# A change to a kernel

A Trainium2 kernel in raw Bass. Each change is traced through the code before it is run; then its result is given, and at the end why.

## The inputs

From the reference program:

~~~python
D_MODEL = 1024
BATCH = 1
SEQ = 512
DEPTH = 1
GRID_W = 64
CTX_LEN = 256
N_HEADS = 16
Q_RANK = 256
KV_RANK = 128
NOPE_DIM = 64
ROPE_DIM = 32
V_DIM = 64
ROPE_THETA = 10000.0
Q_BLOCK = 128
ATTN_SCALE = (NOPE_DIM + ROPE_DIM) ** -0.5
CONV_CH = D_MODEL
CONV_WIDTH = 31
CONV_HALF = CONV_WIDTH // 2
P_HEADS = 8
N_KEYS = 128
N_EXPERTS = N_KEYS * N_KEYS
P_DK = 256
P_TOPK = 16
P_CHUNK = 128
EPS = 1e-6
OFF_Q = 0
OFF_KV = Q_RANK
OFF_CONV = Q_RANK + KV_RANK + ROPE_DIM
OFF_GATE = OFF_CONV + 2 * CONV_CH
N_IN = OFF_GATE + 2 * D_MODEL
DEPTH_2 = 2
N_MIXERS = 2
N_A = (DEPTH_2 + 1) // 2
N_B = DEPTH_2 // 2
A_HEADS = 16
A_QK_DIM = 64
A_V_DIM = 64
A_KV_RANK = 256
IDX_HEADS = 8
IDX_DIM = 64
TOPK_MAX = 256
A_SPLITS = [A_HEADS * A_QK_DIM,
            A_HEADS * A_QK_DIM + A_KV_RANK,
            A_HEADS * A_QK_DIM + A_KV_RANK + IDX_HEADS * IDX_DIM,
            A_HEADS * A_QK_DIM + A_KV_RANK + IDX_HEADS * IDX_DIM + IDX_DIM]
A_IN = A_SPLITS[-1] + IDX_HEADS
def setup_inputs(seed=0):
    out = dict(first_inputs(seed))
    for name, value in second_inputs(seed + 1).items():
        if name != "x":
            out[name + "_2"] = value
    return out
def setup_inputs(seed=0):
    import zlib
    import numpy as np
    out = dict(_drawn_inputs(seed))
    spreads = {}
    factors = {'ctx': 3.555,
     'norm1_g': 5.769,
     'q_norm_g': 8.0,
     'kv_norm_g': 8.0,
     'conv_b': 6.969,
     'conv_ln_g': 5.741,
     'conv_ln_b': 8.0,
     'ada_b_2': 3.517,
     'a_kv_norm_2': 8.0,
     'b_subln_2': 8.0}
    for name, (base, spread) in spreads.items():
        noise = np.random.default_rng([zlib.crc32(name.encode()), seed]).standard_normal(out[name].shape)
        drawn = base * np.exp(spread * noise) if base else spread * noise
        out[name] = __import__('jax').numpy.asarray(drawn.astype(out[name].dtype))
    for name, factor in factors.items():
        out[name] = (out[name] * factor).astype(out[name].dtype)
    return out
~~~

## The kernel

This version passes the check below. Parts that the changes do not touch are left out, as marked.

~~~python
from contextlib import ExitStack
import numpy as np
import concourse.bass as bass
from concourse import mybir
F32 = mybir.dt.float32
F32R = mybir.dt.float32r
U32 = mybir.dt.uint32
ACT = mybir.ActivationFunctionType
ALU = mybir.AluOpType
AX = mybir.AxisListType
P = 128
D = 1024
KC = D // P
T = 512
TC = 256
TB = T // P
KEYS = T + TC
HEADS = 16
PAIRS = HEADS // 2
NOPE, ROPE, VD = 64, 32, 64
QK = NOPE + ROPE
CONV_W = 31
# ... lines 23 to 34 stand in the diff
FF = 4096
EPS1, EPS2 = 1e-6, 1e-5
# ... lines 37 to 45 left out
GRID_W = 64
RING = 4
# ... lines 48 to 58 left out
R_UP = R_PQ + 10
R_G = R_UP + 5
R_UV = R_G + GI + 1
R_D = R_UV + 13
R_DSA_IN = R_D + 32
R_DSA = R_DSA_IN + 2
R_AWO = R_DSA + 4
R_MLP1 = R_AWO + 2
R_DIFF = R_MLP1 + 16
R_BWO = R_DIFF + 6
# ... lines 69 to 83 stand in the diff
                  ("q_norm_g", 2), ("kv_norm_g", 1), ("conv_w", 8 * CONV_W), ("conv_b", 8),
                  ("conv_ln_g", 8), ("conv_ln_b", 8), ("final_g", 8), ("ln_g", 32), ("ln_b", 32),
                  ("a_kv_norm", 2), ("b_subln", 1)]:
    _cols[_name] = _at
# ... lines 88 to 99 stand in the diff
        base = (nc.sbuf_base + 127) // 128 * 128
        def at(kb, name, shape, dt=F32):
            return nc.alloc_sbuf_tensor_at(name, shape, dt, offset=base + int(kb * 1024))
# ... lines 103 to 108 left out
        RH = at(72, "RH", [P, KC, T], F32R)
        RL = at(88, "RL", [P, KC, T], F32R)
# ... lines 111 to 116 left out
        ident = at(122.5, "ident", [P, P])
        ones = at(123, "ones", [P, P])
        MOD = at(123.5, "MOD", [P, MOD_UP, 2])
        MODX = at(123.625, "MODX", [P, MODX_N])
        MOD2 = MODX[:, 32:MODX_N]
# ... lines 122 to 129 left out
        S = 125.5
# ... lines 131 to 171 left out
        E = [at(S + 76 + 2 * m, f"E{m}", [P, TB, PEER_H, TOPK]) for m in range(3)]
        crow = at(S + 76, "crow", [P, D])
        sc_sb = [at(S + 32 + 2 * g, f"sc_sb{g}", [P, TB, NK]) for g in range(16)]
        act_out = [at(104 + 2 * c, f"act_out{c}", [P, ND]) for c in range(RING)]
        Gs = [at(S + 16 * j, f"Gs{j}", [P, P, 32]) for j in range(2)]
# ... lines 177 to 197 stand in the diff
        ident_r = at(104, "ident_r", [P, P], F32R)
        kvT = at(S + 14, "kvT", [P, 2, T])
# ... lines 200 to 227 left out
        ps = ctx.enter_context(nc.psum_tensor("ps", [P, 8, T], F32))
        psf = ps[:].rearrange("p b t -> p (b t)")
        def bank(b, n=T):
            return psf[:, b * T:b * T + n]
        def col(name, k=0, n=1):
            c = _cols[name] + k
            return pk[:, c:c + n]
# ... lines 235 to 237 left out
        hi_done, lo_done, unit_done = sem("hi_done"), sem("lo_done"), sem("unit_done")
# ... lines 239 to 243 left out
        crow_in, crow_done = sem("crow_in"), sem("crow_done")
# ... lines 245 to 265 left out
        e_tp, hot_done, g_mm, g_evac = sem("e_tp"), sem("hot_done"), sem("g_mm"), sem("g_evac")
        g_out = [sem(f"g_out{j}") for j in range(2)]
        gl_in = [sem(f"gl_in{j}") for j in range(2)]
        up_free = sem("up_free")
        act_saved = [sem(f"act_saved{x}") for x in range(2)]
        act_back = [sem(f"act_back{j}") for j in range(2)]
        w_done, wh_done, wl_done = sem("w_done"), sem("wh_done"), sem("wl_done")
# ... lines 273 to 308 left out
        def hi_ahead(act, r, j):
            split_hi(act, *ahead(r, j))
        def lo_ahead(dve, r, j):
            split_lo(dve, *ahead(r, j))
# ... lines 313 to 321 left out
        def slab(h, l, lo=0, n=8):
# ... lines 323 to 339 left out
        def act_squares(act, tl, src, n, w, ready=None):
# ... lines 341 to 354 left out
        def pe_sums(pe, tl, n, w, b=4):
            for k in range(n):
                pe_sum(pe, tl, k, n, w, b)
        def pe_sum(pe, tl, k, n, w, b=4, other=False):
# ... lines 359 to 378 left out
        def act_root(act, tl, n, w, e, b=4):
# ... lines 380 to 385 left out
        def dve_rinv(dve, tl, w, inv=rinv):
# ... lines 387 to 390 left out
        def dve_scale(dve, tl, src, k, w, inv=rinv):
# ... lines 392 to 401 left out
        def dve_scaled(dve, tl, src, n, w, hi=None, lo=None, inv=rinv):
# ... lines 403 to 408 left out
        def act_affine(act, tl, n, w, func, a, b, hi=None, dst=None, k0=0):
# ... lines 410 to 427 left out
        def pe_mean(pe, tl, src, k, made=False, b=5):
# ... lines 429 to 431 left out
            mm = nc.tensor.matmul(bank(b), ones[:], src(k), start=(k == 0), stop=(k == KC - 1))
            if k == KC - 1:
                mm.then_inc(sums_done, 1)
                tl["mean"] += 1
        def dve_centre(dve, tl, src, b=5):
# ... lines 437 to 451 left out
        def pe_dense8(pe, r0, pairs, tl, heads):
            made = tl["made"]
            pe_pair(pe, r0, 0, pairs, lambda k: pe.wait_ge(heads, k + 1))
            for n in range(2, 8):
                if n >= 4:
                    pe.wait_ge(x_made, made + n - 3)
                pe_unit(pe, r0 + n // 4, n % 4, n % 4, pairs).then_inc(unit_done, 1)
# ... lines 459 to 464 stand in the diff
                sp.wait_ge(lo_done, RING * r + j + 1 - RING)
                sp.dma_start(raw[j][:].rearrange("p a b -> p (a b)"),
                             w_all[r * RING + j]).then_inc(landed[j], 16)
            sp.dma_start(pk[:], pack).then_inc(consts_in, 16)
            sp.dma_start(X[:], x_t).then_inc(x_in, 16)
            for q in range(4):
                sp.dma_start(mod_up[q][:].rearrange("p a x -> p (a x)"), w_mods[q]).then_inc(up_in[q], 16)
            for j in range(RING):
                sp.dma_start(raw[j][:].rearrange("p a b -> p (a b)"), w_all[j]).then_inc(landed[j], 16)
                if j == 1:
                    sp.dma_start(CX[:], ctx_t).then_inc(ctx_in, 16)
            sp.dma_start(trig_sb[:], trig).then_inc(trig_in, 16)
            sp.dma_start(trig2[:], trig_q).then_inc(trig_in, 16)
            def modulation(n, slot):
                sp.wait_ge(modx_used, n - 1)
                sp.dma_start(mod_in[slot][:], w_modr[n]).then_inc(mod_landed[slot], 16)
            for x in range(2):
                sp.dma_start(mod_in[x][:], w_modr[x]).then_inc(mod_landed[x], 16)
            for j in range(RING):
                weights(1, j)
            sp.wait_ge(norm_lo, 2 * KC)
            sp.dma_start(crow[:], bass.AP(c_rows.tensor, 0, [[0, P], [1, D]])).then_inc(crow_in, 16)
# ... lines 487 to 493 left out
            with sp.Fori(R_MLA + 4, R_UV) as r:
                for j in range(RING):
                    weights(r, j)
            for j in range(RING):
                weights(R_UV, j)
            for x in range(2):
# ... lines 500 to 527 stand in the diff
                sp.wait_ge(norm_f, NORM_TILES - KC + k + 1)
                sp.dma_start(out[:, k, :], X[:, k, :]).then_inc(out_done, 16)
            sp.wait_ge(out_done, 16 * KC)
        @block.gpsimd
        def _(pool):
# ... lines 533 to 540 left out
                   allow_small_or_imprecise_dtypes=True).then_inc(iota_made, 1)
# ... lines 542 to 575 stand in the diff
                g.affine_select(out=blk, in_=blk, compare_op=ALU.is_ge, fill=LOWEST, base=0,
                                pattern=[[-1, P]], channel_multiplier=1).then_inc(ix_masked, 1)
            pool.wait_ge(bias_out, 16)
            for a in range(2):
                if a:
                    pool.wait_ge(unit_done, RING * R_DIFF)
# ... lines 582 to 589 left out
        def act_root_table(act):
            nc.scalar.activation(lam[:, 6:7], eps[:, 0:1], ACT.Sqrt)
# ... lines 592 to 612 left out
        def act_sources(act):
            sc, A = nc.scalar, att[0]
            def flipped(p):
# ... lines 616 to 618 left out
                sc.activation(Va[p][:].rearrange("p c k -> p (c k)"), bank(2 + p % 2), ACT.Copy).then_inc(A["vr"], 1)
# ... lines 620 to 663 left out
        def act_diff(act):
# ... lines 665 to 703 left out
            def head_out(p):
# ... lines 705 to 708 left out
                sc.activation(f_sb[0][:], t_sb[0][:], ACT.Copy, scale=lam[:, 5:6]).then_inc(A["ort"], 1)
# ... lines 710 to 717 left out
            for p in range(PAIRS):
                u, more = TB * p, p + 1 < PAIRS
# ... lines 720 to 749 left out
        def act_mlp(act, tl, a, r0):
            sc, L = nc.scalar, mlp
            for i in range(2):
                for n in range(16):
                    r, j = r0 + i * 8 + n // 4, n % 4
                    hi_ahead(act, r, j)
# ... lines 756 to 761 stand in the diff
                    hi_ahead(act, r0 + i * 8 + 4 + n // 4, n % 4)
        @block.scalar
        def _(act):
# ... lines 765 to 786 left out
            for j in range(2):
                act.wait_ge(unit_done, j + 1)
                sc.activation(cqT[:, j, :], bank(j), ACT.Copy).then_inc(in_evac_a, 1)
# ... lines 790 to 932 left out
            def scores_out(g):
                act.wait_ge(sc_done, g + 1)
                sc.activation(sc_sb[g][:].rearrange("p b k -> p (b k)"), bank(6 + g % 2),
                              ACT.Copy).then_inc(sc_evac, 1)
            def queries_out(i, r):
                for j in range(RING):
# ... lines 939 to 943 left out
                    sc.activation(qs[g % 2][:], bank(4 + g % 2), ACT.Copy).then_inc(q_ready, 1)
                    if g:
                        scores_out(g - 1)
            def act_early(r, n, c, split=True):
                if split:
                    hi_ahead(act, r, c)
                act.wait_ge(unit_done, RING * r + c + 1)
                act.wait_ge(act_saved[c % 2], 32 * n + 16 * (c // 2))
                sc.activation(act_out[c][:], bank(c, ND), ACT.Gelu).then_inc(up_free, 1)
                act.wait_ge(up_free, RING * n + c + 1 + RING)
                act.dma_start(act_dram[n, :, c, :], act_out[c][:]).then_inc(act_saved[c % 2], 16)
# ... lines 955 to 973 left out
            for m in range(3):
                act.wait_ge(e_tp, m + 1)
                sc.activation(ET[m][:], bank(4 + m), ACT.Copy)
            act.drain().then_inc(e_tp, 1)
# ... lines 978 to 1002 stand in the diff
            def pair_weight(n):
                act.wait_ge(dot_done, n + 1)
                sc.activation(pair_a[:, n % 4:n % 4 + 1], pair_s[:, n:n + 1], ACT.Gelu).then_inc(pair_ready, 1)
# ... lines 1006 to 1028 stand in the diff
            act_root(act, tl, KC, T, 0)
            act_affine(act, tl, KC, T, ACT.Identity, lambda k: gain[:, k, 0:1],
                       lambda k: MOD2[:, k:k + 1], hi=rhk)
            act.dma_start(hotz[:], bias_hot).then_inc(bias_tables, 16)
            act.dma_start(relb[0:BUCKETS, :], rel_bias).then_inc(bias_tables, 16)
            for n in range(8):
                hi_ahead(act, R_DSA_IN + n // 4, n % 4)
                act.wait_ge(unit_done, RING * R_DSA_IN + n + 1)
                dst = kvT[:, n, :] if n < 2 else iqT[:, n - 2, :] if n < 6 else ikT[:] if n == 6 else None
                if dst is not None:
                    sc.activation(dst, bank(n), ACT.Copy).then_inc(ix_evac, 1)
# ... lines 1040 to 1046 left out
            sc.activation(brow[:], psf[0:HEADS, 6 * T:6 * T + BIAS_Z], ACT.Copy).then_inc(bias_ev, 1)
# ... lines 1048 to 1066 left out
            act.dma_start(lb_sb[:], bass.AP(b_lambda.tensor, 0, [[0, P], [1, 256]])).then_inc(lam_in, 16)
# ... lines 1068 to 1073 left out
        def dve_mod(dve, slot, times, at_col, row=crow):
            dve.wait_ge(mod_landed[slot], 16 * times)
            nc.vector.scalar_tensor_tensor(mod_in[slot][:], mod_in[slot][:], 1.0, row[:], ALU.mult, ALU.mult,
                                           accum_out=at_col).then_inc(modx_used, 1)
        def dve_retrieve(dve, tl):
# ... lines 1079 to 1175 left out
            dve.drain()
            v.tensor_tensor(bv, bv, zsum[:].unsqueeze(2).to_broadcast([P, TB * PEER_H, TOPK]), ALU.mult)
# ... lines 1178 to 1190 stand in the diff
        def dve_residual_norm(dve, tl, r0, layer, which):
            v = nc.vector
            g0 = 48 * layer + 16
            v.tensor_scalar(gain[:, :, 1], MOD2[:, g0:g0 + 8], 1.0, None, ALU.add)
            dve.drain()
            for n in range(8):
                lo_ahead(dve, r0 + n // 4, n % 4)
                dve.wait_ge(unit_done, RING * r0 + n + 1)
                v.scalar_tensor_tensor(X[:, n, :], bank(n % 4), gain[:, n, 1:2], X[:, n, :], ALU.mult,
                                       ALU.add).then_inc(x_made, 1)
# ... lines 1201 to 1266 left out
        def dve_diff(dve):
# ... lines 1268 to 1301 left out
            for p in range(PAIRS):
                u, more = TB * p, p + 1 < PAIRS
# ... lines 1304 to 1327 left out
        def dve_mlp(dve, tl, a, r0):
            v, L = nc.vector, mlp
# ... lines 1330 to 1338 stand in the diff
                    v.tensor_tensor(f_sb[n % 2][:], t_sb[n % 2][:], t_sb[n % 2][:],
                                    ALU.mult).then_inc(L["sq"], 1)
                    dve.wait_ge(L["hh"], 32 * a + 16 * i + n + 1)
                    v.tensor_tensor(HL[:, n, :], f_sb[n % 2][:], HH[:, n, :].bitcast(F32),
# ... lines 1343 to 1348 stand in the diff
                        if i == 0:
                            v.tensor_copy(Y2[:, d, :], bank(4 + d % 4)).then_inc(L["acc"], 1)
                        else:
                            v.tensor_tensor(Y2[:, d, :], Y2[:, d, :], bank(4 + d % 4), ALU.add).then_inc(L["acc"], 1)
                            dve.drain()
# ... lines 1354 to 1359 stand in the diff
            v = nc.vector
# ... lines 1361 to 1462 left out
            def rotated(p, b):
# ... lines 1464 to 1467 left out
                for m in range(2):
                    rows = slice(ROPE * m, ROPE * m + ROPE)
# ... lines 1470 to 1494 left out
            for t in range(BLOCKS):
                p, n = t // 8, t % 8
                more = p + 1 < PAIRS
# ... lines 1498 to 1544 left out
            for n in range(8):
# ... lines 1546 to 1553 left out
                v.tensor_tensor(Mg[:, n, :], Mg[:, n, :], f_sb[0][:], ALU.add).then_inc(pw_evac, 1)
# ... lines 1555 to 1558 left out
            for n in range(8):
                lo_ahead(dve, R_OUT + n // 4, n % 4)
                dve.wait_ge(unit_done, RING * R_OUT + n + 1)
                v.scalar_tensor_tensor(X[:, n, :], bank(n % 4), MODX[:, n:n + 1], X[:, n, :],
                                       ALU.mult, ALU.add).then_inc(out_evac, 1)
# ... lines 1564 to 1567 left out
            dve.wait_ge(e_tp, 4)
# ... lines 1569 to 1576 stand in the diff
                        v.tensor_scalar(A1[s % 4][:, x, :], iota[:], ET[0][:, bass.ds(i * 64 + t, 1)],
                                        ET[2][:, bass.ds(i * 64 + t, 1)], ALU.is_equal, ALU.mult)
                    e2 = ET[1][:, bass.ds(i * 64 + 8 * s, 8)].unsqueeze(2).to_broadcast([P, 8, P])
# ... lines 1580 to 1590 stand in the diff
                    dve.wait_ge(act_back[par], 16 * loaded)
                if not (isinstance(q, int) and RING * q + c < 2):
                    dve.wait_ge(wl_done, RING * q + c - 1)
                gl = GL[par][:, :, 32 * c:32 * c + 32]
                v.tensor_tensor(wf[c % 2][:].rearrange("p (b t) -> p b t", b=GB),
                                act_in[par][:, c, :].rearrange("p (b t) -> p b t", b=GB), gl,
                                ALU.mult).then_inc(w_done, 1)
            def weigh_low(q, par, c):
# ... lines 1599 to 1659 stand in the diff
                v.scalar_tensor_tensor(X[:, k, :], bank(k), MODX[:, 24 + k:25 + k], X[:, k, :],
                                       ALU.mult, ALU.add).then_inc(x_made, 1)
            v.tensor_tensor(MOD2[:, 0:48], MOD2[:, 0:48], col("ada_b", 0, 48), ALU.add)
# ... lines 1663 to 1669 left out
            for k in range(KC):
                v.scalar_tensor_tensor(X[:, k, :], X[:, k, :], gain[:, k, 1:2], rinv[:],
# ... lines 1672 to 1680 stand in the diff
            for k in range(2):
                dve_scale(dve, tl, lambda x: kvT[:, x, :], k, T)
            for b in range(1, TB):
# ... lines 1684 to 1687 left out
                for h in range(IDX_H):
# ... lines 1689 to 1693 left out
                    else:
                        v.scalar_tensor_tensor(score[b][:, 0:w], sq[n % 2][:, 0:w], IW[:, b, h:h + 1],
                                               score[b][:, 0:w], ALU.mult, ALU.add).then_inc(ix_add, 1)
# ... lines 1697 to 1722 left out
            v.tensor_reduce(lam[:, 0:2], ss[0][:, 0:128].rearrange("p (a b) -> p a b", a=2), AX.X,
                            ALU.add).then_inc(lam_exp, 1)
# ... lines 1725 to 1761 left out
        def pe_selected(pe):
            A, mm = att[0], nc.tensor.matmul
            def scores(u):
# ... lines 1765 to 1774 left out
                for m in range(2):
                    rows = slice(64 * m, 64 * m + 64)
# ... lines 1777 to 1792 left out
            def values(p, g):
# ... lines 1794 to 1796 left out
                for c in range(2 * g + 2):
                    lo, hi = max(c, 2 * g) * P, (2 * g + 2) * P
                    for m in range(2):
                        rows = slice(64 * m, 64 * m + 64)
# ... lines 1801 to 1813 left out
        def pe_diff(pe, tl):
            A, mm = att[1], nc.tensor.matmul
# ... lines 1816 to 1843 left out
            def scores(u):
# ... lines 1845 to 1851 left out
                for m in range(2):
                    rows = slice(64 * m, 64 * m + 64)
# ... lines 1854 to 1883 left out
            for p in range(PAIRS):
                u, more = TB * p, p + 1 < PAIRS
# ... lines 1886 to 1932 left out
        def _(pe):
            tl = Tally()
            mm = nc.tensor.matmul
# ... lines 1936 to 2120 left out
            def up_one(r, n, c):
                pe.wait_ge(up_free, RING * n + c + 1)
                pe.wait_ge(lo_done, RING * r + c + 1)
                product(c, range(8), bank(c, ND), dense).then_inc(unit_done, 1)
# ... lines 2125 to 2127 left out
            def down(q, par, first=False, last=False):
                for c in range(RING):
                    pe.wait_ge(wl_done, RING * q + c + 1)
                    pe.wait_ge(lo_done, RING * (q + R_D) + c + 1)
                    for d in (4, 5, 6, 7, 0, 1, 2, 3):
                        if first and c == 0 and d < RING:
                            pe.wait_ge(up_free, RING * CHUNK_ROUNDS + d + 1)
# ... lines 2135 to 2152 left out
            for m in range(3):
                for b in range(TB):
                    ins = nc.tensor.transpose(bank(4 + m)[:, b * P:(b + 1) * P],
                                              E[m][:, b].rearrange("p h k -> p (h k)"), ident[:])
                ins.then_inc(e_tp, 1)
# ... lines 2158 to 2165 stand in the diff
                        k = 4 * (s % 2) + x
                        ins = mm(bank(4 + s % 4)[:, x * P:(x + 1) * P], A1[s // 2 % 4][:, k, :],
                                 B1[s // 2 % 4][:, k, :], start=True, stop=True)
# ... lines 2169 to 2180 stand in the diff
            down(0, 0, True)
            down(1, 1)
            with pe.Fori(1, CHUNK_ROUNDS // 2 - 1) as i:
                for x in range(2):
                    down(2 * i + x, x)
            down(CHUNK_ROUNDS - 2, 0)
# ... lines 2187 to 2193 stand in the diff
            pe_fresh(pe, tl, R_DSA_IN, 0, main)
            for n in range(2, 8):
                if n == 4:
                    pe.wait_ge(root_done, tl["root"])
                pe_unit(pe, R_DSA_IN + n // 4, n % 4, n, main).then_inc(unit_done, 1)
# ... lines 2199 to 2232 left out
def rope_tables():
    rows = T // GRID_W
# ... lines 2235 to 2253 left out
def kernel(**inputs):
# ... lines 2255 to 2318 left out
    cs = [a["c"].reshape(8, P), a["c_ctx"].reshape(8, P), a["c_2"].reshape(8, P), a["c_2"].reshape(8, P)]
# ... lines 2320 to 2344 left out
~~~

## The check

Each version is built for the chip and then run in the instruction-level simulator with its race detector on. The run must end, and the outputs must be finite and agree with the reference within bounds. A version can fail by a data race, a semaphore race, a deadlock, NaN or inf, wrong values, a read of memory that it has not written, or a refusal by the build. The simulator fills memory that was never written with NaN and refuses most reads of bytes that still belong to an earlier tile.

## Change 1, to the kernel above

~~~diff
--- before.py
+++ after.py
@@ -23,12 +23,10 @@
 HALF_W = CONV_W // 2
 PEER_H, TOPK, NK = 8, 16, 128
 WIDE, LONG = 4 * TOPK, (TOPK - 4) * 4
-NS = 64
+NS, NA, NB = 96, 64, 32
 ND = T - NS
-PARTS = P // NS
-PER = NS // 32
 GB = ND // 32
-GI = ND // 64
+GI = (GB + 1) // 2
 NORM_TILES = 78
 IDX_H = 8
 SEL = 128
@@ -69,15 +67,13 @@
 R_MLP2 = R_BWO + 2
 ROUNDS = R_MLP2 + 16
 CHUNK_ROUNDS = NK // RING
-DOT_AT = (0, 2)
-ACC_AT = (1, 3)
 EARLY = 12 + GI
 LATE = CHUNK_ROUNDS - EARLY
-MOD_ROUNDS = 18
 LAST_ORDER = (4, 0, 1, 2, 3, 5, 6, 7)
 MOD_UP = 16
 MODX_N = 32 + 96
 MLA_MODS = 32
+UP_MODS = 48
 _cols = {}
 _at = 0
 for _name, _n in [("c", 8 * 4), ("b_mod", 48), ("ada_b", 96), ("norm1_g", 8), ("norm2_g", 8),
@@ -88,12 +84,16 @@
     _at += _n
 PACK = _at
 BIAS_Z = 640
+LATE_DOT = {k * RING * LATE // NB: k for k in range(NB)}
+DOWN_DOT = {4 + k * 116 // NA: NB + k for k in range(NA)}
+DOT_TIME = {**{k: u - RING * LATE for u, k in LATE_DOT.items()}, **{k: v for v, k in DOWN_DOT.items()}}
 def build(nc, w_all, w_mods, w_modr, c_rows, x_t, ctx_t, pack, trig, trig_q, sub_keys, rel_bias, bias_hot, b_lambda, w_uv, out):
     gates_dram = nc.dram_tensor("gates_scratch", [16, P, T], F32).ap()
     peer_gate_dram = nc.dram_tensor("peer_gate_scratch", [GB, P, P * 32], F32).ap()
     act_dram = nc.dram_tensor("act_scratch", [CHUNK_ROUNDS, P, RING, ND], F32).ap()
     bias_row_dram = nc.dram_tensor("bias_row_scratch", [HEADS, P, BIAS_Z], F32)
     bias_rows = bias_row_dram.ap()
+    crow_dram = nc.dram_tensor("crow_scratch", [1, D], F32)
     with ExitStack() as ctx:
         def sem(name):
             return ctx.enter_context(nc.semaphore(name))
@@ -177,21 +177,24 @@
         A1 = [at(S + 32 + 4 * j, f"A1_{j}", [P, 8, P]) for j in range(4)]
         B1 = [at(S + 48 + 4 * j, f"B1_{j}", [P, 8, P]) for j in range(4)]
         ET = [at(S + 70 + 2 * m, f"ET{m}", [P, T]) for m in range(3)]
-        act_in = [at(S + 7 * j, f"act_in{j}", [P, RING, ND]) for j in range(2)]
-        GL = [at(S + 14 + 7 * j, f"GL{j}", [P, GB, P]) for j in range(2)]
-        WH = [at(S + 28 + 7 * j, f"WH{j}", [P, RING, ND], F32R) for j in range(2)]
-        WL = [at(S + 42 + 7 * j, f"WL{j}", [P, RING, ND], F32R) for j in range(2)]
-        UV = [at(kb, f"UV{j}", [P, 2 * D]) for j, kb in enumerate((S + 56, 112, 104))]
+        act_in = [at(S + 6.5 * j, f"act_in{j}", [P, RING, ND]) for j in range(2)]
+        GL = [at(S + 13 + 6.5 * j, f"GL{j}", [P, GB, P]) for j in range(2)]
+        WH = [at(S + 26 + 13 * j, f"WH{j}", [P, RING, ND], F32R) for j in range(2)]
+        WL = [at(S + 32.5 + 13 * j, f"WL{j}", [P, RING, ND], F32R) for j in range(2)]
+        UV = [at(kb, f"UV{j}", [P, 2 * D]) for j, kb in enumerate((S + 52, 112, S + 40, 104))]
+        xrow = [at(kb, f"xrow{j}", [P, D]) for j, kb in enumerate((S + 70, S + 48))]
+        Y = [at(kb, f"Y{j}", [P, D]) for j, kb in enumerate((S + 66, S + 74))]
+        crow2 = at(S + 78, "crow2", [P, D])
+        crow3 = at(108, "crow3", [P, D])
         pair_i = at(S + 64, "pair_i", [P, NS], U32)
-        pair_g = at(S + 64 + NS / 256, "pair_g", [P, NS])
-        pair_s = at(S + 64 + NS / 128, "pair_s", [P, NS])
-        pair_w = at(S + 64 + 3 * NS / 256, "pair_w", [P, NS])
+        pair_g = at(S + 64.375, "pair_g", [P, NS])
+        pair_s = at(S + 64.75, "pair_s", [P, NS])
+        pair_w = at(S + 65.125, "pair_w", [P, NS])
+        fold = [at(S + 65.5, "fold0", [P, NA]), at(S + 65.75, "fold1", [P, NB])]
         pair_a = psum_row
-        fold = at(S + 65, "fold", [P, NS])
-        wf = [at(S + 65.5 + 1.75 * j, f"wf{j}", [P, ND]) for j in range(2)]
-        Y = at(S + 69, "Y", [P, D])
-        xrow = at(S + 73, "xrow", [P, D])
-        crow2 = at(S + 77, "crow2", [P, D])
+        wf = [at(S + 60 + 1.625 * j, f"wf{j}", [P, ND]) for j in range(2)]
+        def uv_slot(k):
+            return 3 if k >= NB and k % 3 == 2 else k % 3
         KVH = at(S, "KVH", [P, 2, T], F32R)
         KVL = at(S + 4, "KVL", [P, 2, T], F32R)
         M = [None] + [at(S + 8 + 2 * b, f"M{b + 1}", [P, T], F32R) for b in range(3)]
@@ -459,6 +462,8 @@
                 pe_mean(pe, tl, xk, n - 2, made=True)
             pe_mean(pe, tl, xk, 6, made=True)
             pe_mean(pe, tl, xk, 7, made=True)
+        def mlp_mod(u):
+            return u % 32 >= 16 or 8 <= u < 16 or u > 32 and u % 2 == 1
         @block.sync
         def _(sp):
             def weights(r, j):
@@ -500,28 +505,31 @@
                 modulation(MLA_MODS + x, x)
             for u in range(3):
                 weights(R_UV + 1, u)
-            with sp.Fori(0, LATE) as i:
+            with sp.Fori(0, UP_MODS // RING - 1) as i:
                 for c in range(RING):
                     weights(i + (R_UV + 1 + (c + 3) // RING), (c + 3) % RING)
                     modulation(i * 4 + (MLA_MODS + 2 + c), c % 2)
-            with sp.Fori(0, MOD_ROUNDS) as q:
-                weights(q + (R_D + 1), 3)
-                modulation(q * 2 + (MLA_MODS + 4 * LATE + 2), 0)
-                weights(q + (R_D + 2), 0)
-                weights(q + (R_D + 2), 1)
-                modulation(q * 2 + (MLA_MODS + 4 * LATE + 3), 1)
-                weights(q + (R_D + 2), 2)
-            weights(R_D + MOD_ROUNDS + 1, 3)
-            with sp.Fori(R_D + MOD_ROUNDS + 2, R_DSA_IN) as r:
+            for c in range(RING):
+                weights(R_UV + UP_MODS // RING + (c + 3) // RING, (c + 3) % RING)
+                if c < 2:
+                    modulation(MLA_MODS + UP_MODS - 2 + c, c)
+            weights(R_UV + UP_MODS // RING + 1, 3)
+            with sp.Fori(R_UV + UP_MODS // RING + 2, R_MLP1 + 1) as r:
                 for j in range(RING):
                     weights(r, j)
-            for u in range(3 * RING + 1):
-                weights(R_DSA_IN + u // RING, u % RING)
-                if u >= 7:
-                    modulation(MODX_N - 13 + u, (u - 7) % 2)
-            for j in range(1, RING):
-                weights(R_DSA_IN + 3, j)
-            with sp.Fori(R_DSA_IN + 4, ROUNDS + 1) as r:
+            for j in range(3):
+                weights(R_MLP1 + 1, j)
+            sp.wait_ge(unit_done, RING * R_MLP1)
+            for x in range(2):
+                modulation(MLA_MODS + UP_MODS + x, x)
+            n = MLA_MODS + UP_MODS + 2
+            for u in range(64):
+                weights(R_MLP1 + (u + 7) // RING, (u + 7) % RING)
+                if mlp_mod(u) and n < MODX_N:
+                    modulation(n, n % 2)
+                    n += 1
+            weights(R_DIFF + 1, 3)
+            with sp.Fori(R_DIFF + 2, ROUNDS + 1) as r:
                 for j in range(RING):
                     weights(r, j)
             for k in range(KC):
@@ -542,34 +550,45 @@
             pool.drain()
             g.affine_select(out=ident[:], in_=ident[:], compare_op=ALU.not_equal, fill=1.0, base=0,
                             pattern=[[-1, P]], channel_multiplier=1).then_inc(consts_made, 1)
-            with pool.Fori(0, GI) as i:
+            with pool.Fori(0, GI - 1) as i:
                 for b in range(2):
                     pool.wait_ge(g_evac, 16 * i + 8 * b + 8)
                     pool.dma_start(peer_gate_dram[i * 2 + b],
                                    Gs[b][:].rearrange("p e t -> p (e t)")).then_inc(g_out[b], 16)
-            for b in range(2):
-                pool.wait_ge(g_out[b], 16 * GI)
+            pool.wait_ge(g_evac, 16 * GI - 8)
+            pool.dma_start(peer_gate_dram[GB - 1], Gs[0][:].rearrange("p e t -> p (e t)")).then_inc(g_out[0], 16)
+            pool.wait_ge(g_out[0], 16 * GI)
+            pool.wait_ge(g_out[1], 16 * (GI - 1))
             def gather(n):
-                if n == 2:
+                if n == NB:
                     for x in range(2):
                         pool.wait_ge(act_saved[x], 32 * CHUNK_ROUNDS)
                 if n >= 3:
                     pool.wait_ge(acc_done, n - 2)
-                g.indirect_dma_start(UV[n % 3][:], None, w_uv,
+                g.indirect_dma_start(UV[uv_slot(n)][:], None, w_uv,
                                      bass.IndirectOffsetOnAxis(ap=pair_i[:, n:n + 1], axis=0)).then_inc(uv_in[n % 3], 16)
             gd = peer_gate_dram.rearrange("b p (r x) -> p b r x", x=P)
+            def chunk_in(q):
+                if q >= 2:
+                    pool.wait_ge(w_done, RING * (q - 1))
+                pool.dma_start(GL[q % 2][:], gd[:, :, q, :]).then_inc(gl_in[q % 2], 16)
+                for x in range(2):
+                    pool.wait_ge(act_saved[x], 32 * (q + 1))
+                pool.dma_start(act_in[q % 2][:], act_dram[q]).then_inc(act_back[q % 2], 16)
             for n in range(2):
                 gather(n)
-            for q in range(CHUNK_ROUNDS + 1):
+            chunk_in(0)
+            chunk_in(1)
+            n = 2
+            for q in range(2, CHUNK_ROUNDS + 1):
+                while n < NS and DOT_TIME[n - 3 if n >= 3 else 0] + 1 < RING * (q - 2):
+                    gather(n)
+                    n += 1
                 if q < CHUNK_ROUNDS:
-                    if q >= 2:
-                        pool.wait_ge(w_done, RING * (q - 1))
-                    pool.dma_start(GL[q % 2][:], gd[:, :, q, :]).then_inc(gl_in[q % 2], 16)
-                    for x in range(2):
-                        pool.wait_ge(act_saved[x], 32 * (q + 1))
-                    pool.dma_start(act_in[q % 2][:], act_dram[q]).then_inc(act_back[q % 2], 16)
-                for n in range(max(PER * (q - 1) + 2, 2), min(PER * q + 2, NS)):
-                    gather(n)
+                    chunk_in(q)
+            while n < NS:
+                gather(n)
+                n += 1
             for b in range(1, TB):
                 pool.wait_ge(ix_scored, b)
                 blk = score[b][:, b * P:(b + 1) * P]
@@ -756,6 +775,9 @@
                     act.wait_ge(unit_done, RING * r + j + 1)
                     act.wait_ge(L["sq"], 32 * a + 16 * i + max(n - 1, 0))
                     sc.activation(t_sb[n % 2][:], bank(j), ACT.Relu).then_inc(L["free"], 1)
+                    if (a, i, n) == (0, 0, 2):
+                        act.wait_ge(crow_in, 48)
+                        act.dma_start(crow3[:], bass.AP(crow_dram, 0, [[0, P], [1, D]])).then_inc(crow_in, 16)
                     act.wait_ge(L["sq"], 32 * a + 16 * i + n + 1)
                     sc.activation(HH[:, n, :], f_sb[n % 2][:], ACT.Copy).then_inc(L["hh"], 1)
                 for n in range(16):
@@ -978,25 +1000,29 @@
             act.dma_start(crow2[:], bass.AP(c_rows.tensor, D, [[0, P], [1, D]])).then_inc(crow_in, 16)
             for c in range(2, RING):
                 act_early(R_UP + 4, 10, c)
-            with act.Fori(0, GI) as i:
+            def act_gates(i, b):
+                act.wait_ge(g_out[b], 16 * i)
+                for s in range(8):
+                    if s % 4 == 0:
+                        hi_ahead(act, i + R_G, 2 * b + s // 4)
+                    act.wait_ge(g_mm, 16 * i + 8 * b + s + 9)
+                    sc.activation(Gs[b][:, :, 4 * s:4 * s + 4],
+                                  bank(4 + s % 4).rearrange("p (t e) -> p e t", t=4),
+                                  ACT.Copy).then_inc(g_evac, 1)
+                    if s % 4 == 3:
+                        act_early(i + R_G, i + 11, 2 * b + s // 4, False)
+            with act.Fori(0, GI - 1) as i:
                 for b in range(2):
-                    act.wait_ge(g_out[b], 16 * i)
-                    for s in range(8):
-                        if s % 4 == 0:
-                            hi_ahead(act, i + R_G, 2 * b + s // 4)
-                        act.wait_ge(g_mm, 16 * i + 8 * b + s + 9)
-                        sc.activation(Gs[b][:, :, 4 * s:4 * s + 4],
-                                      bank(4 + s % 4).rearrange("p (t e) -> p e t", t=4),
-                                      ACT.Copy).then_inc(g_evac, 1)
-                        if s % 4 == 3:
-                            act_early(i + R_G, i + 11, 2 * b + s // 4, False)
+                    act_gates(i, b)
+            act_gates(GI - 1, 0)
+            for c in range(2, RING):
+                act_early(R_G + GI - 1, EARLY - 2, c)
             for c in range(RING):
                 act_early(R_G + GI, EARLY - 1, c)
             act.wait_ge(crow_in, 32)
             sc.activation(crow2[:], crow2[:], ACT.Silu).then_inc(crow_done, 1)
-            with act.Fori(0, LATE - 1) as i:
-                for c in range(RING):
-                    act_early(i + R_UV, i + EARLY, c)
+            act.wait_ge(crow_done, 2)
+            act.dma_start(crow_dram.ap(), crow2[0:1, :]).then_inc(crow_in, 16)
             def act_w(q, par, c):
                 act.wait_ge(w_done, RING * q + c + 1)
                 sc.activation(WH[par][:, c, :], wf[c % 2][:], ACT.Copy).then_inc(wh_done, 1)
@@ -1006,23 +1032,25 @@
                 act.wait_ge(pair_ready, 2 * n + 1)
                 sc.activation(pair_w[:, n:n + 1], pair_a[:, n % 4:n % 4 + 1], ACT.Copy,
                               scale=pair_g[:, n:n + 1]).then_inc(pair_ready, 1)
-            def act_down(q, par, more=True):
+            def act_down(q, par):
                 for c in range(RING):
                     hi_ahead(act, q + R_D, c)
-                    if more and c % 2 == 0:
+                    if q + 1 < CHUNK_ROUNDS and c % 2 == 0:
                         act_w(q + 1, 1 - par, c)
                         act_w(q + 1, 1 - par, c + 1)
-                    if more and c in DOT_AT:
-                        pair_weight(PER * (q + 1) + DOT_AT.index(c))
-            for c in range(RING):
-                act_early(R_D - 1, CHUNK_ROUNDS - 1, c)
-                act_w(0, 0, c)
-                if c in DOT_AT:
-                    pair_weight(DOT_AT.index(c))
-            for q in range(CHUNK_ROUNDS - 1):
+                    if RING * q + c in DOWN_DOT:
+                        pair_weight(DOWN_DOT[RING * q + c])
+            for i in range(LATE):
+                for c in range(RING):
+                    act_early(R_UV + i, EARLY + i, c)
+                    if i == LATE - 1:
+                        act_w(0, 0, c)
+                    if RING * i + c in LATE_DOT:
+                        pair_weight(LATE_DOT[RING * i + c])
+            for q in range(CHUNK_ROUNDS):
+                if q == CHUNK_ROUNDS - 1:
+                    act_root_table(act)
                 act_down(q, q % 2)
-            act_root_table(act)
-            act_down(CHUNK_ROUNDS - 1, 1, False)
             for n, k in enumerate(LAST_ORDER):
                 act.wait_ge(x_made, n + 1)
                 act_squares(act, tl, lambda x: X[:, k, :], 1, T)
@@ -1178,13 +1206,16 @@
             for c in range(2):
                 lo_ahead(dve, R_UP + 4, c)
             dve.drain()
-            for x in range(PARTS):
-                tok, rows = slice(P - NS, P), slice(NS * x, NS * x + NS)
-                hs = slice(PEER_H // PARTS * x, PEER_H // PARTS * (x + 1))
-                of = lambda m: E[m][tok, TB - 1, hs, :].rearrange("p h k -> p (h k)")
-                v.scalar_tensor_tensor(pair_s[rows], of(0), float(NK), of(1), ALU.mult, ALU.add)
-                v.tensor_copy(pair_g[rows], of(2))
-            v.tensor_tensor(fold[:], ident[:, 0:NS], ident[:, NS:P], ALU.add)
+            for lo, w, c0 in ((P - NA, NA, NB), (P - NS, NB, 0)):
+                for x in range(P // w):
+                    tok, rows = slice(lo, lo + w), slice(w * x, w * x + w)
+                    hs, cs = slice(PEER_H * w // P * x, PEER_H * w // P * (x + 1)), slice(c0, c0 + w)
+                    of = lambda m: E[m][tok, TB - 1, hs, :].rearrange("p h k -> p (h k)")
+                    v.scalar_tensor_tensor(pair_s[rows, cs], of(0), float(NK), of(1), ALU.mult, ALU.add)
+                    v.tensor_copy(pair_g[rows, cs], of(2))
+            v.tensor_tensor(fold[0][:], ident[:, 0:NA], ident[:, NA:P], ALU.add)
+            dve.drain()
+            v.tensor_tensor(fold[1][:], fold[0][:, 0:NB], fold[0][:, NB:NA], ALU.add)
             dve.drain()
             v.tensor_copy(pair_i[:], pair_s[:])
             dve.drain()
@@ -1330,9 +1361,19 @@
             g0 = 48 * a + 40
             v.tensor_scalar(gain[:, :, 1], MOD2[:, g0:g0 + 8], 1.0, None, ALU.add)
             dve.drain()
+            tl["mod"] = MLA_MODS + UP_MODS
+            def row_mod():
+                n = tl["mod"]
+                if n == MLA_MODS + UP_MODS:
+                    dve.wait_ge(crow_in, 64)
+                if n < MODX_N:
+                    dve_mod(dve, n % 2, n // 2 + 1, MODX[:, n:n + 1], crow3)
+                tl["mod"] += 1
             for i in range(2):
                 for n in range(16):
                     lo_ahead(dve, r0 + i * 8 + n // 4, n % 4)
+                    if a == 0 and mlp_mod(32 * i + n):
+                        row_mod()
                     dve.wait_ge(L["free"], 32 * a + 16 * i + n + 1)
                     if 16 * i + n >= 2:
                         dve.wait_ge(L["hh"], 32 * a + 16 * i + n - 1)
@@ -1343,6 +1384,8 @@
                                     ALU.subtract).then_inc(L["hl"], 1)
                 for n in range(16):
                     lo_ahead(dve, r0 + i * 8 + 4 + n // 4, n % 4)
+                    if a == 0:
+                        row_mod()
                     if n % 2:
                         d = n // 2
                         dve.wait_ge(unit_done, RING * (r0 + i * 8 + 4 + n // 4) + n % 4 + 1)
@@ -1354,6 +1397,9 @@
                             v.scalar_tensor_tensor(X[:, d, :], Y2[:, d, :], gain[:, d, 1:2], X[:, d, :],
                                                    ALU.mult, ALU.add).then_inc(x_made, 1)
             dve.drain()
+            if a == 0:
+                v.tensor_tensor(MOD2[:, 48:96], MOD2[:, 48:96], col("ada_b", 48, 48), ALU.add)
+                dve.drain()
         @block.vector
         def _(dve):
             tl = Tally()
@@ -1569,8 +1615,8 @@
             for c in range(2, RING):
                 lo_ahead(dve, R_UP + 4, c)
             iob = iota[:].unsqueeze(1).to_broadcast([P, 8, P])
-            with dve.Fori(0, GI) as i:
-                for s in range(8):
+            def hots(i, n):
+                for s in range(n):
                     dve.wait_ge(g_mm, 16 * i + 2 * s + 2)
                     for x in range(8):
                         t = 8 * s + x
@@ -1580,11 +1626,18 @@
                     v.tensor_tensor(B1[s % 4][:], e2, iob, ALU.is_equal).then_inc(hot_done, 1)
                     if s % 2:
                         lo_ahead(dve, i + R_G, s // 2)
+            with dve.Fori(0, GI - 1) as i:
+                hots(i, 8)
+            hots(GI - 1, 4)
+            for c in range(2, RING):
+                lo_ahead(dve, R_G + GI - 1, c)
             for c in range(RING):
                 lo_ahead(dve, R_G + GI, c)
             dve.wait_ge(e_tp, 5)
-            for x in range(PARTS):
-                v.tensor_copy(xrow[NS * x:NS * x + NS], psf[0:NS, 4 * T:4 * T + D])
+            for j, w in enumerate((NA, NB)):
+                for x in range(P // w):
+                    v.tensor_copy(xrow[j][w * x:w * x + w], psf[0:w, (4 + 2 * j) * T:(4 + 2 * j) * T + D])
+            dve.drain()
             def weigh(q, par, c, loaded):
                 if c == 0:
                     dve.wait_ge(gl_in[par], 16 * loaded)
@@ -1599,61 +1652,52 @@
                 dve.wait_ge(wh_done, RING * q + c + 1)
                 v.tensor_tensor(WL[par][:, c, :], wf[c % 2][:], WH[par][:, c, :].bitcast(F32),
                                 ALU.subtract).then_inc(wl_done, 1)
-            def in_lo(r, c):
-                lo_ahead(dve, r, c)
-                n = MODX_N - 8 + RING * (r - R_DSA_IN) + c
-                dve_mod(dve, n % 2, n // 2 + 1, MODX[:, n:n + 1], crow2)
             def up_lo(i, c):
                 lo_ahead(dve, i + R_UV, c)
-                dve_mod(dve, c % 2, i * 2 + (MLA_MODS // 2 + 1 + c // 2),
-                        MODX[:, bass.ds(i * 4 + (MLA_MODS + c), 1)], crow2)
-            def down_mod(q, y):
-                n = MLA_MODS + 4 * LATE + 2 * q + y
-                dve_mod(dve, y, n // 2 + 1, MODX[:, n:n + 1], crow2)
+                n = MLA_MODS + RING * i + c
+                if n < MLA_MODS + UP_MODS:
+                    dve_mod(dve, n % 2, n // 2 + 1, MODX[:, n:n + 1], crow2)
             def dot(n):
+                u, x = UV[uv_slot(n)], xrow[n < NB]
                 dve.wait_ge(uv_in[n % 3], 16 * (n // 3) + 16)
-                v.scalar_tensor_tensor(UV[n % 3][:, 0:D], UV[n % 3][:, 0:D], 1.0, xrow[:], ALU.mult, ALU.mult,
+                v.scalar_tensor_tensor(u[:, 0:D], u[:, 0:D], 1.0, x[:], ALU.mult, ALU.mult,
                                        accum_out=pair_s[:, n:n + 1]).then_inc(dot_done, 1)
             def gathered(n):
                 dve.wait_ge(pair_ready, 2 * n + 2)
-                w = pair_w[:, n:n + 1]
+                row, w, y = UV[uv_slot(n)][:, D:2 * D], pair_w[:, n:n + 1], Y[n < NB]
                 if n:
                     dve.wait_ge(acc_done, n)
-                    ins = v.scalar_tensor_tensor(Y[:], UV[n % 3][:, D:2 * D], w, Y[:], ALU.mult, ALU.add)
+                if n in (0, NB):
+                    ins = v.tensor_scalar(y[:], row, w, None, ALU.mult)
                 else:
-                    ins = v.tensor_scalar(Y[:], UV[n % 3][:, D:2 * D], w, None, ALU.mult)
+                    ins = v.scalar_tensor_tensor(y[:], row, w, y[:], ALU.mult, ALU.add)
                 ins.then_inc(acc_done, 1)
-            def pair_step(r, c):
-                if c in ACC_AT:
-                    gathered(PER * r + ACC_AT.index(c))
-                if c in DOT_AT:
-                    dot(PER * r + DOT_AT.index(c))
-            def down_lo(q, par, loaded=None, mods=False):
+            def pair_step(at, u):
+                if u - 1 in at:
+                    gathered(at[u - 1])
+                if u in at:
+                    dot(at[u])
+            def down_lo(q, par):
                 for c in range(RING):
                     lo_ahead(dve, q + R_D, c)
-                    if loaded is not None:
+                    if q + 1 < CHUNK_ROUNDS:
                         if c % 2 == 0:
-                            weigh(q + 1, 1 - par, c, loaded)
-                            weigh(q + 1, 1 - par, c + 1, loaded)
+                            weigh(q + 1, 1 - par, c, (q + 1) // 2 + 1)
+                            weigh(q + 1, 1 - par, c + 1, (q + 1) // 2 + 1)
                         else:
                             weigh_low(q + 1, 1 - par, c - 1)
                             weigh_low(q + 1, 1 - par, c)
-                    if loaded is not None:
-                        pair_step(q + 1, c)
-                    if mods and c % 2 == 0:
-                        down_mod(q, c // 2)
+                    pair_step(DOWN_DOT, RING * q + c)
             dve.wait_ge(crow_done, 2)
-            with dve.Fori(0, LATE - 1) as i:
+            for i in range(LATE):
                 for c in range(RING):
                     up_lo(i, c)
-            for c in range(RING):
-                up_lo(LATE - 1, c)
-                weigh(0, 0, c, 1)
-                weigh_low(0, 0, c)
-                pair_step(0, c)
-            for q in range(CHUNK_ROUNDS - 1):
-                down_lo(q, q % 2, (q + 1) // 2 + 1, q < MOD_ROUNDS)
-            down_lo(CHUNK_ROUNDS - 1, 1)
+                    if i == LATE - 1:
+                        weigh(0, 0, c, 1)
+                        weigh_low(0, 0, c)
+                    pair_step(LATE_DOT, RING * i + c)
+            for q in range(CHUNK_ROUNDS):
+                down_lo(q, q % 2)
             dve.wait_ge(unit_done, RING * R_DSA_IN)
             dve.wait_ge(e_tp, 6)
             for k in LAST_ORDER:
@@ -1672,9 +1716,8 @@
                                        ALU.mult, ALU.mult)
             v.memset(relb[BUCKETS:BUCKETS + 1, :], NEG).then_inc(relb_made, 1)
             for n in range(8):
-                in_lo(R_DSA_IN + n // 4, n % 4)
-            dve.drain()
-            v.tensor_tensor(MOD2[:, 48:96], MOD2[:, 48:96], col("ada_b", 48, 48), ALU.add)
+                lo_ahead(dve, R_DSA_IN + n // 4, n % 4)
+            dve.drain()
             dve.wait_ge(iw_tp, 1)
             v.tensor_copy(IW[:].rearrange("p b h -> p (b h)"), bank(5, TB * IDX_H))
             dve_rinv(dve, tl, T)
@@ -2158,8 +2201,8 @@
             for c in range(2, RING):
                 up_one(R_UP + 4, 10, c)
             pe.drain().then_inc(g_mm, 8)
-            with pe.Fori(0, GI) as i:
-                for s in range(16):
+            def gates(i, n):
+                for s in range(n):
                     pe.wait_ge(hot_done, 8 * i + s // 2 + 1)
                     pe.wait_ge(g_evac, 16 * i + max(s - 3, 0))
                     for x in range(4):
@@ -2169,12 +2212,18 @@
                     ins.then_inc(g_mm, 1)
                     if s % 4 == 3:
                         up_one(i + R_G, i + 11, s // 4)
+            with pe.Fori(0, GI - 1) as i:
+                gates(i, 16)
+            gates(GI - 1, 8)
+            for c in range(2, RING):
+                up_one(R_G + GI - 1, EARLY - 2, c)
             up(R_G + GI, EARLY - 1)
-            pe.wait_ge(g_evac, 16 * GI)
-            for k in range(KC):
-                o = bank(4 + k // 4)[0:NS, k % 4 * P:(k % 4 + 1) * P]
-                mm(o, RH[:, k, ND:T].bitcast(F32), ident[:], start=True, stop=False)
-                ins = mm(o, RL[:, k, ND:T].bitcast(F32), ident[:], start=False, stop=True)
+            pe.wait_ge(g_evac, 16 * GI - 8)
+            for j, (lo, w) in enumerate(((T - NA, NA), (T - NS, NB))):
+                for k in range(KC):
+                    o = bank(4 + 2 * j + k // 4)[0:w, k % 4 * P:(k % 4 + 1) * P]
+                    mm(o, RH[:, k, lo:lo + w].bitcast(F32), ident[:], start=True, stop=False)
+                    ins = mm(o, RL[:, k, lo:lo + w].bitcast(F32), ident[:], start=False, stop=True)
             ins.then_inc(e_tp, 1)
             with pe.Fori(0, LATE) as i:
                 up(i + R_UV, i + EARLY)
@@ -2187,7 +2236,8 @@
             down(CHUNK_ROUNDS - 1, 1, False, True)
             pe.wait_ge(acc_done, NS)
             for k in LAST_ORDER:
-                ins = mm(bank(k)[:, ND:T], Y[:, k * P:(k + 1) * P], fold[:], start=True, stop=True)
+                mm(bank(k)[:, ND:ND + NB], Y[1][:, k * P:(k + 1) * P], fold[1][:], start=True, stop=True)
+                ins = mm(bank(k)[:, T - NA:T], Y[0][:, k * P:(k + 1) * P], fold[0][:], start=True, stop=True)
             ins.then_inc(e_tp, 1)
             tl["made"] += KC
             pe_sums(pe, tl, KC, T)
~~~

### Trace

1. Hunks in order.
 - Constants: NS 64→96, NA=64, NB=32, so ND=416, GB=13, GI=7, EARLY=19, LATE=13. DOT tables, UP_MODS=48 and crow_dram are new.
 - SBUF map: act_in, GL, WH, WL, four UV slots, two xrow, two Y, two fold, wf, crow2 moved, crow3 new.
 - SP: weight and modulation order; 48 of the rows move into the first MLP.
 - Pool: odd number of gate blocks, `chunk_in`, gathers scheduled by DOT_TIME.
 - ScalarE: crow3 load, `act_gates` tail, crow_dram store, unrolled late loop.
 - VectorE: packing of pairs, fold, `row_mod`, `hots` tail, xrow copies, dots, unrolled loops.
 - TensorE: `gates` tail, transposes into banks 4–7, two fold matmuls.

2. Sizes. act_in is 4·416·4=6656 B=6.5 KB: S..S+13. GL is 13·512=6656 B: S+13..26. WH0 26–32.5, WL0 32.5–39, WH1 39–45.5, WL1 45.5–52. UV0 52–60, wf 60–63.25, pair_i/g/s/w at 384 B each fill 64–65.5, fold0 to 65.75, fold1 to 65.875, Y0 66–70, xrow0 70–74, Y1 74–78, crow2 78–82. The end equals that of E (S+82). The overlaps left are UV slot 2 (S+40..48) and xrow1 (S+48..52) with WH1/WL1 and A1/B1, slot 3 (104) with act_out, and xrow0/Y1 with ET/E.

3. Does the first gather hit B1/A1 still read by TensorE? Pool waits `g_out[0], 16 * GI` and `g_out[1], 16 * (GI - 1)`; the last store waits g_evac 104, and ScalarE reaches 6·16+8=104 only after every gate matmul. Slots 0 and 2 are then free. xrow is written after `e_tp` 5, which trails those matmuls, and the Trainium skill states matmuls complete in program order. Closed.

4. Does slot 2 collide with WH1/WL1? Its last user is n=29 (32%3=2 takes slot 3). `gathered(30)` waits acc_done 30 on VectorE, so row 29 is consumed before weigh(1,...) signals w_done, on which ScalarE's WH1 write waits. WL1 over xrow1 is a VectorE write after dot(31), and gathered(31) waits through pair_ready for that dot. Slot 3: n=32 is the first user, and `if n == NB` waits act_saved 1024 on both semaphores. Ordered.

5. Tail of the gates. Fori covers i=0..5. For i=6: hots s=0..3 reach token 384+31=415=ND-1; TensorE s=0..7 waits hot_done up to 48+4=52, exactly what is raised. TensorE does up_one c=0,1 inside and c=2,3 after; ScalarE hi_ahead and act_early do likewise; VectorE lo_ahead gives 0,1 and then 2,3. n=i+11=17=EARLY-2. Pool stores blocks 0..11, then 12. All counts meet.

6. Can the pool order deadlock? LATE_DOT places k at 52k/32: 0,1,3,...,50; each gathered follows one step later, the last at 51. DOWN_DOT gives 4,5,7,9,...,118, last gathered 119<128. At q=2 the threshold is 0: DOT_TIME[31]+1=-1, so gathers 2..34 are issued; n=35 needs 5<0 and stays. Gather 32 waits for all act_saved, which needs late ScalarE steps only, and those need dots up to 31, already issued. Gather 34 waits acc_done 32, reached at late step 51. VectorE needs chunk 0 up to there, and chunks 0 and 1 were issued first. chunk_in(2) then waits w_done 4.

7. A middle trip: n=35 is issued at q=4 (5<8), after chunk_in(3), which waits w_done 8 from weigh(1) in down_lo(0). It waits acc_done 33, at step 5 in down_lo(1), which needs chunk 2. dot(35) is at step 9. In general chunk_in(q-1) waits for a weigh at step 4q-10, at most DOT_TIME[n-3]+3, earlier than dot(n). The last dot, n=95, is at 118; its gather waits for row 92's accumulation at about 113. No cycle. uv_in[n%3] has one gather in flight, since acc_done n-2 retires n-3 first.

8. Packing. `(64,64,32)`: partitions 64..127 of the last block are tokens 448..511, columns 32..95, four heads per part. `(32,32,0)`: tokens 416..447, columns 0..31, two heads in each of four parts. Starts are multiples of 32, and both SBUF inputs of the scalar_tensor_tensor begin in one quadrant. fold1 sums p mod 32 and fold0 p mod 64. `xrow[n < NB]` and `Y[n < NB]` choose index 1 for the 32-token set; both loops put NB at j=1. Y[0] and Y[1] each start with a tensor_scalar at n=32 and n=0. Never-written reads are excluded.

9. PSUM. Transposes go to banks 4,5 rows 0..63 and 6,7 rows 0..31, after g_evac 104. Each column block is a start/stop pair issued adjacently, so clearing bits harms no open group. VectorE reads them after e_tp 5. down(0) writes banks 4..7 after wl_done, raised after those copies and a drain. The fold matmuls' `start=True` clears bits, not data, as the skill's PSUM page says, and the down groups in columns 0..415 have finished. Fine.

10. Modulation counts. SP: 32,33; eleven trips give 34..77; then 78,79. VectorE takes n<80 over the first 48 late steps. mlp_mod is true for u=8..31 (24), odd 33..47 (8), 48..63 (16): 48, exactly 80..127. SP preloads 80,81 and sends 46 more; `modulation(n)` waits for the slot's former row. Weights run to R_DIFF+1 slot 2, then slot 3, then the Fori: none is skipped. MOD2[48:96] gets its bias after a drain at the end of MLP 0, before the second layer reads it; MOD2[0:48] (MODX 32..79) is full earlier.

11. crow path. crow_in goes 32 → 48 (crow_dram store) → 64 (crow3). ScalarE waits crow_done 2 before the store, and 48 before the reload; VectorE waits 64 at u=8, while ScalarE issues at n=2. No cycle. Is the store's read of crow2 (S+78..82) ordered with the next writer of those bytes? No printed wait on 48 stands before MLP 0; the buffers placed there during the sparse attention are in left-out lines. Likewise the earlier users of 108..112 before crow3, and mod_in's place during the MLP, are left out; crow3 follows a wait on L["sq"], and the first reload into mod_in a wait on unit_done through R_MLP1.

12. Table switching: the last Gelu is at step 118 (q=29), before act_root_table at q=31. Removed names (PARTS, PER, DOT_AT, MOD_ROUNDS) have no printed use left.

13. Forecast: a pass is likely. The riskiest printed new access is slot 3 over act_out, closed by `if n == NB` with act_saved 1024. What remains is a possible data race on crow2's stored row, or on crow3 or mod_in in reused space, resting on lines not printed.

Verdict before the run: it passes the check (chance of passing: 70 in 100).

### Result

The version passed the check. It also gave the right result on a Trainium2 chip.

## Why change 1 passed

A near version deadlocked:

~~~text
DeadlockException: Deadlock detected!
simulate(): machine quiescent with 41 timeline(s) still parked — deadlock:
  core 0 I-12436: parked on SemWait { wait: SyncWait { sync_type: semaphore, id: 123, ant_name: Some("crow_in"), wait_mode: sem_ge_imm, wait_value: Some(64), wait_reg: None }, receive_overhead_ns: 11 }
  core 0 I-1556: parked on SemWait { wait: SyncWait { sync_type: semaphore, id: 109, ant_name: Some("unit_done"), wait_mode: sem_ge_imm, wait_value: Some(436), wait_reg: None }, receive_overhead_ns: 8 }
[cut]
~~~

From that version to this one:

~~~diff
--- before.py
+++ after.py
@@ -464,5 +464,5 @@
             pe_mean(pe, tl, xk, 7, made=True)
         def mlp_mod(u):
-            return u % 32 >= 16 or u % 2 == 1
+            return u % 32 >= 16 or 8 <= u < 16 or u > 32 and u % 2 == 1
         @block.sync
         def _(sp):
~~~

The place most easily broken is the first use of crow3. In `act_mlp`, ScalarE issues the crow3 load only at `if (a, i, n) == (0, 0, 2)`, after its n=1 trip has passed `act.wait_ge(L["sq"], 32 * a + 16 * i + n + 1)`, that is sq 2. VectorE raises sq 2 with its n=1 product. Its first `row_mod` waits `dve.wait_ge(crow_in, 64)`, which the crow3 load completes.

In the near version, `u % 2 == 1` made `mlp_mod(1)` true. VectorE stopped at n=1 on crow_in 64, before raising sq 2; ScalarE stopped at n=1 on sq 2, before the load. The message prints the crow_in wait at 64. The ScalarE wait is not in the printed part, but that half follows from the code: the load stands behind sq 2, which only VectorE's n=1 product raises. The unit_done 436 waiter is likely Pool's `RING * R_DIFF` wait, a consequence.

Now `8 <= u < 16` puts the first row at n=8. Beyond `hi_ahead`, ScalarE's n=2 trip needs only unit_done, sq 1 for the Relu and crow_in 48 before the load, so VectorE's trips 0 to 7 run without the row and the load goes out. The total stays 48 rows in both versions. The rule comes from the code: the wait must come after sq values that the issuing engine needs.

The trace in hindsight. Step 11 decided it: "VectorE waits 64 at u=8, while ScalarE issues at n=2. No cycle." The facts are right, but the sq waits that make n=1 fatal were not traced, and step 13 named slot 3 as riskiest.

False: step 2, "The overlaps left are": slot 0 (S+52..60) also lies in B1 (S+48..64), and crow3 (108..112) in slot 3 (104..112). Its list also lacks act_in, GL and part of WH0 over Gs (S..S+32), and crow2 (S+78..82) over E[1] and E[2]. Step 7, "a weigh at step 4q-10": it is 4q-14; for q=4, w_done 8 is raised at step 2. The conclusion stands. Step 11, "the earlier users of 108..112 ... are left out": slot 3 and act_out[2], act_out[3] are printed.

Step 11's doubts on crow2 and mod_in rested on left-out lines; the simulator reported no race, and the chip run was right.

To carry over. When a change makes one engine wait on a load that another engine issues inside a shared loop, list the handshakes (here L["sq"]) the issuer must pass first, and check that the waiter raises them before its first wait.
